# A change to a kernel

A Trainium2 kernel in raw Bass. Each change is traced through the code before it is run; then its result is given, and at the end why.

## The inputs

From the reference program:

~~~python
D_MODEL = 1024
BATCH = 1
SEQ = 2048
DEPTH = 1
N_MIXERS = 3
NORM_EPS = 1e-6
RW_HEAD = 64
RW_HEADS = D_MODEL // RW_HEAD
RW_WIDTH = RW_HEADS * RW_HEAD
RW_DECAY_RANK = 64
RW_AAA_RANK = 64
RW_VRES_RANK = 32
RW_GN_EPS = 64e-5
SSD_EXPAND = 2
SSD_WIDTH = SSD_EXPAND * D_MODEL
SSD_HEAD = 64
SSD_HEADS = SSD_WIDTH // SSD_HEAD
SSD_GROUPS = 8
SSD_STATE = 128
SSD_CONV = 4
SSD_CHUNK = 128
SSD_CONV_DIM = SSD_WIDTH + 2 * SSD_GROUPS * SSD_STATE
SB_HEAD = 64
SB_HEADS = D_MODEL // SB_HEAD
SB_WIDTH = SB_HEADS * SB_HEAD
SB_BLOCK = 128
SB_SCALE = 1.0 / math.sqrt(SB_HEAD)
MIX_WIDTH = D_MODEL
CONV_WIDTH = MIX_WIDTH // 2
ATTN_HEADS = 8
HEAD_DIM = (MIX_WIDTH - CONV_WIDTH) // ATTN_HEADS
ATTN_WIDTH = ATTN_HEADS * HEAD_DIM
CONV_K = 3
DILATED_CONFIGS = ((128, 1), (512, 4), (2048, 16))
Q_BLOCK = 128
NUM_BUCKETS = 32
MAX_DISTANCE = 1024
EPS = 1e-6
NEG = -1e30
_drawn_inputs = setup_inputs
def setup_inputs(seed=0):
    out = dict(first_inputs(seed))
    for name, value in second_inputs(seed + 1).items():
        if name != "x":
            out[name + "_2"] = value
    return out
def setup_inputs(seed=0):
    import zlib
    import numpy as np
    out = dict(_drawn_inputs(seed))
    spreads = {}
    factors = {'l0_w_up': 4.522,
     'l0_gn_b': 8.0,
     'conv_b_2': 8.0,
     'q_norm_w_2': 8.0,
     'k_norm_w_2': 8.0,
     'rel_bias_2': 3.568}
    for name, (base, spread) in spreads.items():
        noise = np.random.default_rng([zlib.crc32(name.encode()), seed]).standard_normal(out[name].shape)
        drawn = base * np.exp(spread * noise) if base else spread * noise
        out[name] = __import__('jax').numpy.asarray(drawn.astype(out[name].dtype))
    for name, factor in factors.items():
        out[name] = (out[name] * factor).astype(out[name].dtype)
    return out
~~~

## The kernel

This version passes the check below. Parts that the changes do not touch are left out, as marked.

~~~python
import math
from contextlib import ExitStack
import numpy as np
import concourse.bass as bass
from concourse import mybir
F32 = mybir.dt.float32
F16 = mybir.dt.float16
ALU = mybir.AluOpType
ACT = mybir.ActivationFunctionType
AX = mybir.AxisListType
ds = bass.ds
T = 2048
D = 1024
KT = D // 128
HALF = T // 2
HB = HALF // 512
RANK = 64
EPS = 1e-6
VEC_NAMES = ["norm1", "mu_r", "mu_k", "mu_v", "mu_g", "mu_w", "mu_a", "w0", "a0", "k_k", "k_a", "r_k",
             "gn_w", "gn_b", "norm2"]
V = {n: KT * i for i, n in enumerate(VEC_NAMES)}
NVEC = KT * len(VEC_NAMES)
DILATIONS = (1, 4, 16)
WINDOW_HALF = 64
QB = 128
BUCKETS = 32
MAX_DISTANCE = 1024
NEG = -1e30
SKEW = 383
HEADS = 8
DH = 64
OROW = HEADS * (DH + 2)
VROW = HEADS * (DH + 1)
class Semaphores:
    def __init__(self, nc, scope):
        self.nc, self.made = nc, []
        scope.callback(self.clear)
    def new(self, name):
        self.made.append(self.nc.alloc_semaphore(name))
        return self.made[-1]
    def clear(self):
        self.nc.clear_and_free_semaphores(self.made)
        self.nc.all_engine_barrier()
# ... lines 44 to 47 left out
    def __init__(self, eng, sems, per, t, ahead=1, lag=0):
        self.eng, self.sems, self.per, self.t, self.ahead, self.sent = eng, sems, per, t, ahead, {}
# ... lines 50 to 60 left out
    def need(self, name, k=None):
        self.back(0, name, k)
# ... lines 63 to 66 left out
    def did(self, ins, name, by=1):
        ins.then_inc(self.sems[name], by)
        self.firm = False
        self.sent[name] = self.sent.get(name, 0) + by
# ... lines 71 to 74 left out
def product_parts(w_hi, w_lo, x_hi, x_lo):
    return ((w_hi, x_hi), (w_hi, x_lo), (w_lo, x_hi))
def normed_projections(nc, src, h, gain, vec, w_in, proj):
    with ExitStack() as c:
        sems = Semaphores(nc, c)
        def sb(n, shape, dt=F32):
            return c.enter_context(nc.sbuf_tensor(f"pj_{n}", shape, dt))
        def sem(n):
            return sems.new(f"pj_{n}")
# ... lines 84 to 88 left out
        w_lo = sb("w_lo", [128, KT, KT, 128], F32R)
        w_hi = sb("w_hi", [128, KT, KT, 128], F32R)
        out_sb = [sb(f"out{i}", [128, QT]) for i in range(2)]
        scaled = sb("scaled", [128, QT])
        sq = [scaled, out_sb[1]]
# ... lines 94 to 100 left out
        s_diff, s_x, s_x_hi, s_x_lo, s_w_hi, s_w_lo = (sem(n) for n in ("diff", "x", "x_hi", "x_lo", "w_hi", "w_lo"))
        s_w = sem("w")
        s_mm, s_ps_free, s_sig = sem("mm"), sem("ps_free"), sem("sig")
        s_out, s_scaled = [sem(f"out{i}") for i in range(2)], sem("scaled")
        block = c.enter_context(nc.Block())
        w_cols = w_in.rearrange("(k p) n -> p k n", p=128)
        proj_rows = proj.rearrange("q (j p) t -> q p j t", p=128)
# ... lines 108 to 263 left out
        def _(act):
            def high(k, quarter, n, _):
                act.wait_ge(s_x, n + 1)
                act.copy(x_hi[quarter % 2][:, k, :], x[k % 2][:]).then_inc(s_x_hi, 1)
# ... lines 268 to 284 left out
            def body(q, r, last):
# ... lines 286 to 308 left out
                act.dma_start(proj_rows[q, :, j, t0:t0 + QT], out_sb[o][:]).then_inc(s_out[o], 16)
                if q == 1:
                    act.dma_start(proj_rows[6, :, j, t0:t0 + QT], scaled[:]).then_inc(s_scaled, 16)
            act.sem_inc(s_ps_free, 2)
            act.sem_inc(s_out[0], 16)
            act.sem_inc(s_out[1], 16)
            act.preload_act_table_set("natural_log_exp_and_others")
            for k in range(1, KT, 2):
                act.dma_start(h[:, k, tokens(0)], src[:, k, 0:QT]).then_inc(s_first[0][k], 16)
# ... lines 318 to 332 left out
            blocks(act, body)
# ... lines 334 to 485 stand in the diff
RW_N = 64
# ... lines 487 to 525 left out
class Tile:
    def __init__(self, eng, sems, per, t):
        self.eng, self.sems, self.per, self.t = eng, sems, per, t
    def need(self, name, k=None):
        per = self.per[name]
        self.eng.wait_ge(self.sems[name], self.t * per + (per if k is None else k))
    def prev(self, name, k=None):
        if self.t > 0:
            per = self.per[name]
# ... lines 535 to 541 stand in the diff
            return c.enter_context(nc.sbuf_tensor(f"rw_{n}", shape, dt))
# ... lines 543 to 557 stand in the diff
        mat_b, mat_k = ([sb(f"{n}{i}", [128, 2, KT, 128]) for i in range(2)] for n in ("mat_b", "mat_k"))
        lt_hi, lt_lo, lt_less, x16, y16, w16 = (sb(n, compact, F16) for n in ("lt_hi", "lt_lo", "lt_less", "x16", "y16",
                                                                              "w16"))
        xt32, z_sb = sb("xt32", compact), sb("z", [128, NCH, KT, RW_N])
# ... lines 562 to 573 stand in the diff
        def bc(v):
            return vec[:, V[v]:V[v] + KT].unsqueeze(2).to_broadcast(tile)
# ... lines 576 to 583 left out
        def rows(g):
            return slice(RW_N * g, RW_N * (g + 1))
# ... lines 586 to 596 left out
        def wide(a, g):
# ... lines 598 to 603 stand in the diff
        TILES = T // 128
# ... lines 605 to 611 left out
        def _(sp):
            def load(t, name, q, freed):
                if t < TILES:
                    at = Tile(sp, S, RW_PER, t)
                    for reader in freed:
                        at.prev(reader)
                    at.did(sp.dma_start(inputs[name][:], p_view[q, :, :, tokens(t)]), f"in_{name}", 16)
            def step(n, f, b):
                if n:
# ... lines 621 to 623 left out
                    sp.dma_start(v_in[n.t % 2][:], p_view[2, :, :, tokens(n.t)]).then_inc(s_in_v[n.t % 2], 16)
# ... lines 625 to 631 left out
                if f:
# ... lines 633 to 649 stand in the diff
            pool.memset(gneps[:], GN_EPS).then_inc(s_init, 1)
            pool.tensor_copy(unit16[:], const("unit", CHUNK)).then_inc(s_init, 1)
            pool.tensor_copy(seed16[:], const("merge", CHUNK)).then_inc(s_init, 1)
            pool.tensor_tensor(spread_g[:].rearrange("p j c -> p (j c)"), spread_g[:].rearrange("p j c -> p (j c)"),
# ... lines 654 to 663 stand in the diff
                    b.did(pool.tensor_tensor(bv[:], bv[:], bc("gn_b"), ALU.add), "gb")
# ... lines 665 to 679 left out
                if n:
# ... lines 681 to 684 left out
                    n.did(pool.tensor_tensor(rk[:], r_in[:], am[:], ALU.mult), "rk")
# ... lines 686 to 694 stand in the diff
                    act.copy(wide(x16, g), PS[:, XB[g], :])
                    f.did(act.copy(wide(y16, g), PS[:, YB[g], :]), "xy_sb")
            def tokens_of(f, i, dst):
# ... lines 698 to 700 left out
            def key_squares(t):
                if t < TILES:
                    at = Tile(act, S, RW_PER, t)
                    at.need("in_kkr")
                    if t >= 3:
                        Tile(act, S, RW_PER, t - 3).need("var")
                    at.did(act.activation(sq[:], kkr[:], ACT.Square), "ksq")
# ... lines 708 to 721 left out
            def step(n, f, b):
# ... lines 723 to 740 left out
                flat = csum[:].rearrange("p j (c s) -> p j c s", s=CHUNK)
# ... lines 742 to 748 left out
                if b:
                    b.need("var")
# ... lines 751 to 756 stand in the diff
                    n.did(act.activation(csum[:], csum[:], ACT.Exp, scale=DECAY), "pinv")
# ... lines 758 to 777 left out
                if n:
                    key_squares(n.t + 1)
                if f:
# ... lines 781 to 790 stand in the diff
            def masked(f, l):
# ... lines 792 to 812 left out
            def decay_sums(n, i):
                n.need("in_sw")
                J = slice(2 * i, 2 * i + 2)
                n.did(dve.tensor_tensor_scan(csum[:, J, :].rearrange("p j s -> p (j s)"), const("restart", 256),
                                             sw_in[:, J, :].rearrange("p j s -> p (j s)"), 0.0, ALU.mult, ALU.add),
                      "scan")
# ... lines 819 to 829 left out
            def m_sum(f, ci):
                f.need("m", ci + 1)
                f.did(dve.tensor_tensor(mtmp[:], bank(MB, RW_N), state(f.t, ci)[:], ALU.add), "m_add")
            def m_next(f, ci):
                f.need("m_add", ci + 1)
# ... lines 835 to 841 stand in the diff
                if f:
                    masked(f, 1)
# ... lines 844 to 850 stand in the diff
                    masked(f, 2)
                if n:
# ... lines 853 to 870 stand in the diff
                    n.need("kk")
# ... lines 872 to 890 left out
                    n.did(dve.tensor_tensor(bt[:], bt[:], kkr[:], ALU.mult), "bt")
# ... lines 892 to 899 left out
                    f.did(dve.tensor_tensor(bv[:], two(4), v_in[f.t % 2][:], ALU.mult), "bv")
# ... lines 901 to 905 left out
                    n.did(dve.tensor_tensor(kt[:], am[:], csum[:], ALU.mult), "kt")
# ... lines 907 to 926 left out
                    turn_seed(n, 1)
# ... lines 928 to 935 stand in the diff
                    last = pe.matmul(PS[P, b, 0:128], sel(j), src[:, j, :], start=j < 2, stop=j >= KT - 2,
# ... lines 937 to 962 left out
            def merges(f, l):
                for g in range(2):
                    f.need("w_sb", 2 * (l - 1) + g + 1)
                    for j in range(KT):
                        for ci in range(NCH):
                            R = chunk(ci)
                            pe.matmul(bank(XB[g], CHUNK)[R, j, :], y16[R, g, j, :], w16[R, g, j, :],
                                      start=True, stop=True, skip_group_check=True)
                    for j in range(KT):
                        for ci in range(NCH):
                            R = chunk(ci)
                            last = pe.matmul(bank(YB[g], CHUNK)[R, j, :], w16[R, g, j, :], y16[R, g, j, :],
                                             start=True, stop=True, skip_group_check=True)
                    f.did(last, "xy")
# ... lines 977 to 1077 left out
            def key_sums(t):
                if t < TILES:
                    at = Tile(pe, S, RW_PER, t)
                    at.need("ksq")
                    if t > 0:
                        at.prev("a_sb", 6)
                    at.did(sums_by_head(sq, 6), "ksum")
# ... lines 1085 to 1101 left out
            def step(n, f, b):
# ... lines 1103 to 1108 left out
                if b:
# ... lines 1110 to 1113 left out
                    b.need("u_sb1")
# ... lines 1115 to 1133 stand in the diff
                    b.did(sums_by_head(sq, 4), "var")
# ... lines 1135 to 1185 left out
                if n:
# ... lines 1187 to 1197 stand in the diff
    TILES = ATT + 4 * CB
    h2_hi, h2_lo = h2
    early_hi, early_lo = early
    with ExitStack() as c:
        sems = Semaphores(nc, c)
        def sb(scope, n, shape, dt=F32):
            return scope.enter_context(nc.sbuf_tensor(f"dm_{n}", shape, dt))
        def sem(n):
            return sems.new(f"dm_{n}")
        w = [sb(c, f"w{i}", [128, KT, 128]) for i in range(2)]
        w_hi, w_lo = (sb(c, n, [128, RING, KT, 128], F32R) for n in ("w_hi", "w_lo"))
        vec, gain, eps = sb(c, "vec", [128, 4, CB]), sb(c, "gain", [128, 2]), sb(c, "eps", [128, 1])
# ... lines 1210 to 1222 left out
        s_y, s_out = ([sem(f"{n}{k}") for k in range(KT)] for n in ("y", "out"))
# ... lines 1224 to 1228 left out
        s_vec, s_zero, s_cmm, s_gc, s_zu, s_tap, s_gb, s_sig, s_sil, s_yc, s_conv = (sem(n) for n in (
            "vec", "zero", "cmm", "gc", "zu", "tap", "gb", "sig", "sil", "yc", "conv"))
        s_gain, s_one, s_amm, s_sq, s_raw, s_ms, s_var, s_root, s_back, s_norm, s_zsig, s_gate = (sem(n) for n in (
            "gain", "one", "amm", "sq", "raw", "ms", "var", "root", "back", "norm", "zsig", "gate"))
        s_store = [[sem(f"store{i}{hv}") for hv in range(2)] for i in range(2)]
        block = c.enter_context(nc.Block())
        wo_cols, wi_cols = (a.rearrange("(k p) n -> p k n", p=128) for a in (w_out, w_in))
        src_v, res_v, dst_v = (a.rearrange("(j p) t -> p j t", p=128) for a in (src, residual, dst))
        rows = {n: qk[n].rearrange("(j p) t -> j p t", p=128) for n in range(2)}
        rows[2] = z_gate.rearrange("(j p) t -> j p t", p=128)
# ... lines 1239 to 1241 left out
        def cols(b):
            return slice(512 * b, 512 * b + 512)
# ... lines 1244 to 1296 left out
        def _(sp):
# ... lines 1298 to 1346 left out
            for k in range(KT):
                sp.wait_ge(s_out[k], 16 * NB)
# ... lines 1349 to 1352 left out
        def _(pool):
            pool.memset(ones[:], 1.0).then_inc(s_ones, 1)
            pool.memset(eps[:], EPS).then_inc(s_ones, 1)
            for b in range(NB):
                for j in range(1, KT):
# ... lines 1358 to 1361 left out
                    pool.tensor_tensor(acc[:], acc[:], sq[n % 2][:], ALU.add).then_inc(s_acc, 1)
# ... lines 1363 to 1368 stand in the diff
                    pool.memset(out[i][hv][:, :, :, DH:DH + 1], 1.0).then_inc(s_one, 1)
        @block.scalar
        def _(act):
            def weights(N):
# ... lines 1373 to 1378 left out
                act.copy(w_hi[:, slot(N)], w[N % 2][:]).then_inc(s_w_hi, 1)
            def y_high(b, k):
# ... lines 1381 to 1386 left out
                act.copy(y_hi[:, k, :], y_in(b, k)).then_inc(s_y_hi, 1)
# ... lines 1388 to 1402 left out
            def high(b, k):
                act.wait_ge(s_scaled, KT * b + k + 1)
                act.copy(h2_hi[:, k, cols(b)], x2(b, k)).then_inc(s_high, 1)
# ... lines 1406 to 1594 left out
            def low(b, k):
                dve.wait_ge(s_high, KT * b + k + 1)
                dve.tensor_tensor(h2_lo[:, k, cols(b)], x2(b, k), h2_hi[:, k, cols(b)],
                                  ALU.subtract).then_inc(s_low, 1)
# ... lines 1599 to 1729 left out
def window_attention(nc, qk_dram, v_rows, skew, s_skew, ident, partial):
    NG = len(DILATIONS)
    STEPS, TILES = window_steps()
    NS = len(STEPS)
    NV, NO = 8, 6
    with ExitStack() as c:
        sems = Semaphores(nc, c)
        def sb(n, shape, dt=F32):
            return c.enter_context(nc.sbuf_tensor(f"wa_{n}", shape, dt))
        def sem(n):
            return sems.new(f"wa_{n}")
        table = sb("table", [128, NG, HEADS, 256])
        qk = [sb(f"qk{i}", [128, CB, T]) for i in range(2)]
# ... lines 1743 to 1755 left out
        s_out = [sem(f"out{i}") for i in range(NO)]
        s_stage, s_scores, s_reduced, s_exps, s_turned, s_weights, s_values, s_copied = (
            sem(n) for n in ("stage", "scores", "reduced", "exps", "turned", "weights", "values", "copied"))
        block = c.enter_context(nc.Block())
# ... lines 1760 to 1937 left out
            def copy(t, hf):
                act.wait_ge(s_values, 4 * t + 2 * hf + 2)
                act.copy(ob[t % NO][:, 4 * hf:4 * hf + 4, 0:DH + 1],
                         O_PS[hf][:, 0:4 * (DH + 1)].rearrange("p (h e) -> p h e", e=DH + 1)).then_inc(s_copied, 1)
# ... lines 1942 to 1951 left out
def merged_output(nc, partial, z_gate, y_conv, w_out, residual, dst, ident):
    NG, NB, BANKS, RING = len(DILATIONS), T // 512, 6, 3
    with ExitStack() as c:
        sems = Semaphores(nc, c)
        def sb(n, shape, dt=F32):
            return c.enter_context(nc.sbuf_tensor(f"mo_{n}", shape, dt))
        def sem(n):
            return sems.new(f"mo_{n}")
        w_hi, w_lo = (sb(n, [128, KT, KT, 128], F32R) for n in ("w_hi", "w_lo"))
# ... lines 1961 to 1965 left out
        y2 = [sb(f"y2{i}", [128, CB, 128]) for i in range(2)]
# ... lines 1967 to 1972 left out
        s_w, s_res, s_out = ([sem(f"{n}{i}") for i in range(k)] for n, k in (("w", 2), ("res", RING), ("out", RING)))
# ... lines 1974 to 1978 left out
        block = c.enter_context(nc.Block())
        w_cols = w_out.rearrange("(k p) n -> p k n", p=128)
# ... lines 1981 to 1983 left out
        def cols(b):
            return slice(512 * b, 512 * b + 512)
# ... lines 1986 to 2056 left out
            def high(b, i):
                act.wait_ge(s_gated, 4 * b + i + 1)
                act.copy(y_hi[b % 2][:, CB:KT, quarter(i)], y2[i % 2][:]).then_inc(s_hi, 1)
# ... lines 2060 to 2081 left out
        def _(pool):
            for n in range(4 * NB):
                pool.wait_ge(s_prod, n + 1)
                pool.tensor_tensor(prod[n % 2][:, 0], prod[n % 2][:, 0], prod[n % 2][:, 1], ALU.add).then_inc(s_add, 1)
                pool.wait_ge(s_add, 2 * n + 1)
                pool.tensor_tensor(prod[n % 2][:, 0], prod[n % 2][:, 0], prod[n % 2][:, 2], ALU.add).then_inc(s_add, 1)
# ... lines 2088 to 2182 left out
            def low(b, i):
                dve.wait_ge(s_hi, 4 * b + i + 1)
                dve.tensor_tensor(y_lo[b % 2][:, CB:KT, quarter(i)], y2[i % 2][:], y_hi[b % 2][:, CB:KT, quarter(i)],
                                  ALU.subtract).then_inc(s_lo, 1)
# ... lines 2187 to 2254 left out
def build(nc, xT, vecs, gn_row, consts, w_in, w_up, a_up, w_out, w_in2, cvec, gains, rel_bias, onehot, w_out2, outT,
          dbg=None):
    NG = len(DILATIONS)
# ... lines 2258 to 2260 left out
        return nc.dram_tensor(n, shape, F32, kind="Internal").ap()
    proj, yT, x2T = dram("proj", (7, D, T)), dram("yT", (D, T)), dram("x2T", (D, T))
    y_conv, z_gate = dram("y_conv", (CW, T)), dram("z_gate", (CW, T))
    qk_dram, v_rows = dram("qk_dram", (2, CW, T)), dram("v_rows", (T, VROW))
    lines = dram("lines", (NG * HEADS, SKEW))
    skew, partial = dram("skew", (NG * HEADS, 128 * SKEW)), dram("partial", (NG, T, OROW))
    with ExitStack() as c:
        sems = Semaphores(nc, c)
        vec = c.enter_context(nc.sbuf_tensor("vec", [128, NVEC], F32))
        s_const, s_skew = sems.new("s_const"), sems.new("s_skew")
        with nc.Block() as block:
            @block.sync
            def _(sp):
                sp.dma_start(vec[:], vecs).then_inc(s_const, 16)
                sp.wait_ge(s_const, 16)
        with ExitStack() as c1:
# ... lines 2277 to 2286 stand in the diff
                    with nc.sbuf_tensor("early_lo", [128, KT, T], F32) as early_lo:
# ... lines 2288 to 2294 stand in the diff
    import concourse.bacc as bacc
# ... lines 2296 to 2300 left out
    arrays = dict(
        xT=a["x"][0].T,
        vecs=np.stack(order).reshape(-1, KT, 128).transpose(2, 0, 1).reshape(128, -1),
        gn_row=a["l0_gn_w"][None], consts=shape_constants(),
        w_in=a["l0_w_in"], w_up=a["l0_w_up"], a_up=a["l0_a_up"], w_out=a["l0_w_out"], w_in2=a["w_in_2"],
        cvec=conv.reshape(4, CB, 128).transpose(2, 0, 1),
        gains=np.stack([np.tile(a["q_norm_w_2"], 2), np.tile(a["k_norm_w_2"], 2)], 1),
        rel_bias=a["rel_bias_2"], onehot=bucket_constants(), w_out2=a["w_out_2"],
# ... lines 2309 to 2316 left out
~~~

## The check

Each version is built for the chip and then run in the instruction-level simulator with its race detector on. The run must end, and the outputs must be finite and agree with the reference within bounds. A version can fail by a data race, a semaphore race, a deadlock, NaN or inf, wrong values, a read of memory that it has not written, or a refusal by the build. The simulator fills memory that was never written with NaN and refuses most reads of bytes that still belong to an earlier tile.

## Change 1, to the kernel above

~~~diff
--- before.py
+++ after.py
@@ -334,152 +334,157 @@
             for i in range(2):
                 act.wait_ge(s_out[i], 16 * sum(out_of(n) == i for n in range(4 * PER)) + 16)
             act.wait_ge(s_scaled, 16 * PER)
-def rwkv_low_rank(nc, h, vec, w_in, w_up, a_up, proj, rel_bias, onehot, lines):
+def low_rank_buffers(nc, c):
+    def sb(n, shape, dt=F32):
+        return c.enter_context(nc.sbuf_tensor(f"lr_{n}", shape, dt))
+    lo_w, here, back = (sb(n, [128, KT, 2 * RANK]) for n in ("lo_w", "here", "back"))
+    w_hi, w_lo = ([sb(f"{n}{i}", [128, KT, 2 * RANK], F32R) for i in range(2)] for n in ("w_hi", "w_low"))
+    h_hi, h_lo = ([sb(f"{n}{i}", [128, KT, 513], F32R) for i in range(2)] for n in ("h_hi", "h_low"))
+    up = sb("up", [128, D])
+    lo = sb("lo", [128, T])
+    out = [sb(f"out{i}", [128, 2, 512]) for i in range(4)]
+    rb = sb("rb", [BUCKETS + 1, HEADS])
+    hot = sb("hot", [BUCKETS + 1, len(DILATIONS), SKEW])
+    flat = sb("flat", [HEADS, len(DILATIONS), SKEW])
+    up_ps = [c.enter_context(nc.psum_tensor(f"lr_up{i}", [128, 2, 512], F32)) for i in range(3)]
+    down_ps = [c.enter_context(nc.psum_tensor(f"lr_down{i}", [128, 512], F32)) for i in range(2)]
+    return (lo_w, here, back, w_hi, w_lo, h_hi, h_lo, up, lo, out, rb, hot, flat, up_ps, down_ps)
+def low_rank_programs(sems, buffers, h, vec, w_in, w_up, a_up, proj, rel_bias, onehot, lines):
     NB = T // 512
-    with ExitStack() as c:
-        sems = Semaphores(nc, c)
-        def sb(n, shape, dt=F32):
-            return c.enter_context(nc.sbuf_tensor(f"lr_{n}", shape, dt))
-        def sem(n):
-            return sems.new(f"lr_{n}")
-        lo_w, here, back = (sb(n, [128, KT, 2 * RANK]) for n in ("lo_w", "here", "back"))
-        w_hi, w_lo = ([sb(f"{n}{i}", [128, KT, 2 * RANK], F32R) for i in range(2)] for n in ("w_hi", "w_low"))
-        h_hi, h_lo = ([sb(f"{n}{i}", [128, KT, 513], F32R) for i in range(2)] for n in ("h_hi", "h_low"))
-        up = sb("up", [128, D])
-        lo = sb("lo", [128, T])
-        out = [sb(f"out{i}", [128, 2, 512]) for i in range(4)]
-        down_ps = [c.enter_context(nc.psum_tensor(f"lr_down{i}", [128, 512], F32)) for i in range(2)]
-        up_ps = [c.enter_context(nc.psum_tensor(f"lr_up{i}", [128, 2, 512], F32)) for i in range(3)]
-        rb = sb("rb", [BUCKETS + 1, HEADS])
-        hot = sb("hot", [BUCKETS + 1, len(DILATIONS), SKEW])
-        flat = sb("flat", [HEADS, len(DILATIONS), SKEW])
-        s_neg, s_bias, s_line, s_flat, s_lines = (sem(n) for n in ("neg", "bias", "line", "flat", "lines"))
-        s_lo_w, s_up_w = sem("lo_w"), sem("up_w")
-        s_back, s_here = sem("back"), sem("here")
-        s_w_hi, s_w_lo, s_h_hi, s_h_lo = (sem(n) for n in ("w_hi", "w_low", "h_hi", "h_low"))
-        s_down, s_lo, s_up, s_sig = (sem(n) for n in ("down", "lo", "up", "sig"))
-        s_out = [sem(f"out{i}") for i in range(4)]
-        block = c.enter_context(nc.Block())
-        w_cols = w_in.rearrange("(k p) n -> p k n", p=128)
-        proj_rows = proj.rearrange("q (j p) t -> q p j t", p=128)
-        def rows(r):
-            return slice(RANK * r, RANK * (r + 1))
-        def cols(b):
-            return slice(512 * b, 512 * b + 512)
-        @block.sync
-        def _(sp):
-            sp.dma_start(lo_w[:], w_cols[:, :, 4 * D:4 * D + 2 * RANK]).then_inc(s_lo_w, 16)
-            sp.dma_start(up[rows(0)], w_up).then_inc(s_up_w, 16)
-            sp.dma_start(up[rows(1)], a_up).then_inc(s_up_w, 16)
-            for n in range(NB * KT):
-                b, j = n // KT, n % KT
-                sp.wait_ge(s_sig, 2 * n + 2)
-                sp.dma_start(proj_rows[4:6, :, j, cols(b)].rearrange("q p t -> p q t"),
-                             out[n % 4][:]).then_inc(s_out[n % 4], 16)
-            for i in range(4):
-                sp.wait_ge(s_out[i], 16 * (NB * KT // 4))
-        @block.gpsimd
-        def _(pool):
-            pool.memset(rb[:], NEG).then_inc(s_neg, 1)
-            pool.wait_ge(s_neg, 1)
-            pool.dma_start(rb[0:BUCKETS, :], rel_bias).then_inc(s_bias, 16)
-            pool.dma_start(hot[:], onehot).then_inc(s_bias, 16)
-            pool.wait_ge(s_flat, len(DILATIONS))
-            pool.dma_start(lines.rearrange("(g n) x -> n g x", n=HEADS), flat[:]).then_inc(s_lines, 16)
-            pool.wait_ge(s_lines, 16)
-        @block.vector
-        def _(dve):
-            dve.wait_ge(s_lo_w, 16)
-            for r in range(2):
-                m = V["mu_w"] + r * KT
-                dve.tensor_tensor(back[:, :, rows(r)], lo_w[:, :, rows(r)],
-                                  vec[:, m:m + KT].unsqueeze(2).to_broadcast([128, KT, RANK]),
-                                  ALU.mult).then_inc(s_back, 1)
-            dve.wait_ge(s_back, 2)
-            dve.tensor_tensor(here[:], lo_w[:], back[:], ALU.subtract).then_inc(s_here, 1)
-            for i, weights in enumerate((back, here)):
-                dve.wait_ge(s_w_hi, i + 1)
-                dve.tensor_tensor(w_lo[i][:], weights[:], w_hi[i][:], ALU.subtract).then_inc(s_w_lo, 1)
-            for b in range(NB):
-                if b >= 2:
-                    dve.wait_ge(s_down, b - 1)
-                for k in range(KT):
-                    dve.wait_ge(s_h_hi, KT * b + k + 1)
-                    dve.tensor_tensor(h_lo[b % 2][:, k, :], h[:, k, 512 * b:512 * b + 513], h_hi[b % 2][:, k, :],
-                                      ALU.subtract).then_inc(s_h_lo, 1)
-                if b == 0:
-                    for g in range(len(DILATIONS)):
-                        dve.wait_ge(s_line, g + 1)
-                        dve.tensor_copy(flat[:, g, :], up_ps[g][0:HEADS, 0, 0:SKEW]).then_inc(s_flat, 1)
-        @block.tensor
-        def _(pe):
-            def down(b):
-                if b >= 2:
-                    pe.wait_ge(s_lo, 2 * (b - 1))
-                for k in range(KT):
-                    pe.wait_ge(s_h_lo, KT * b + k + 1)
-                    for i in range(2):
-                        parts = product_parts(w_hi[i][:, k, :], w_lo[i][:, k, :], h_hi[b % 2][:, k, i:i + 512],
-                                              h_lo[b % 2][:, k, i:i + 512])
-                        for m, (wp, hp) in enumerate(parts):
-                            last = pe.matmul(down_ps[b % 2][:], wp, hp, start=k == 0 and i == 0 and m == 0,
-                                             stop=k == KT - 1 and i == 1 and m == len(parts) - 1)
-                last.then_inc(s_down, 1)
-            def raised(b):
-                pe.wait_ge(s_lo, 2 * (b + 1))
-                for j in range(KT):
-                    n = b * KT + j
-                    if n >= 3:
-                        pe.wait_ge(s_sig, 2 * (n - 2))
-                    else:
-                        pe.wait_ge(s_flat, n + 1)
-                    for r in range(2):
-                        pe.matmul(up_ps[n % 3][:, r, :], up[rows(r), 128 * j:128 * j + 128], lo[rows(r), cols(b)],
-                                  start=True, stop=True).then_inc(s_up, 1)
-            pe.wait_ge(s_w_lo, 2)
-            down(0)
-            pe.wait_ge(s_bias, 32)
-            for g in range(len(DILATIONS)):
-                pe.matmul(up_ps[g][0:HEADS, 0, 0:SKEW], rb[:], hot[:, g, :], start=True, stop=True).then_inc(s_line, 1)
-            pe.wait_ge(s_up_w, 32)
-            for b in range(1, NB):
-                down(b)
-                raised(b - 1)
-            raised(NB - 1)
-        @block.scalar
-        def _(act):
-            def low(b):
-                act.wait_ge(s_down, b + 1)
-                act.activation(lo[rows(0), cols(b)], down_ps[b % 2][rows(0), :], ACT.Tanh).then_inc(s_lo, 1)
-                act.activation(lo[rows(1), cols(b)], down_ps[b % 2][rows(1), :], ACT.Copy).then_inc(s_lo, 1)
-            def sigmoids(b):
-                for j in range(KT):
-                    n = b * KT + j
-                    act.wait_ge(s_up, 2 * n + 2)
-                    if n >= 4:
-                        act.wait_ge(s_out[n % 4], 16 * (n // 4))
-                    for r in range(2):
-                        v = V["w0" if r == 0 else "a0"] + j
-                        act.activation(out[n % 4][:, r, :], up_ps[n % 3][:, r, :], ACT.Sigmoid,
-                                       bias=vec[:, v:v + 1]).then_inc(s_sig, 1)
-            def high(b):
-                if b >= 2:
-                    act.wait_ge(s_down, b - 1)
-                for k in range(KT):
-                    act.copy(h_hi[b % 2][:, k, :], h[:, k, 512 * b:512 * b + 513]).then_inc(s_h_hi, 1)
-            act.wait_ge(s_back, 2)
-            act.copy(w_hi[0][:], back[:]).then_inc(s_w_hi, 1)
-            act.wait_ge(s_here, 1)
-            act.copy(w_hi[1][:], here[:]).then_inc(s_w_hi, 1)
-            high(0)
-            high(1)
-            low(0)
-            for b in range(1, NB):
-                if b + 1 < NB:
-                    high(b + 1)
-                low(b)
-                sigmoids(b - 1)
-            sigmoids(NB - 1)
+    lo_w, here, back, w_hi, w_lo, h_hi, h_lo, up, lo, out, rb, hot, flat, up_ps, down_ps = buffers
+    def sem(n):
+        return sems.new(f"lr_{n}")
+    s_neg, s_bias, s_line, s_flat, s_lines = (sem(n) for n in ("neg", "bias", "line", "flat", "lines"))
+    s_lo_w, s_up_w = sem("lo_w"), sem("up_w")
+    s_back, s_here = sem("back"), sem("here")
+    s_w_hi, s_w_lo, s_h_hi, s_h_lo = (sem(n) for n in ("w_hi", "w_low", "h_hi", "h_low"))
+    s_down, s_lo, s_up, s_sig = (sem(n) for n in ("down", "lo", "up", "sig"))
+    s_out = [sem(f"out{i}") for i in range(4)]
+    w_cols = w_in.rearrange("(k p) n -> p k n", p=128)
+    proj_rows = proj.rearrange("q (j p) t -> q p j t", p=128)
+    def rows(r):
+        return slice(RANK * r, RANK * (r + 1))
+    def cols(b):
+        return slice(512 * b, 512 * b + 512)
+    def sync(sp, ahead):
+        sp.dma_start(lo_w[:], w_cols[:, :, 4 * D:4 * D + 2 * RANK]).then_inc(s_lo_w, 16)
+        sp.dma_start(up[rows(0)], w_up).then_inc(s_up_w, 16)
+        sp.dma_start(up[rows(1)], a_up).then_inc(s_up_w, 16)
+        for n in range(NB * KT):
+            b, j = n // KT, n % KT
+            sp.wait_ge(s_sig, 2 * n + 2)
+            sp.dma_start(proj_rows[4:6, :, j, cols(b)].rearrange("q p t -> p q t"),
+                         out[n % 4][:]).then_inc(s_out[n % 4], 16)
+            if n == 2 * KT - 1:
+                sp.wait_ge(s_h_lo, NB * KT)
+                for i in range(4):
+                    sp.wait_ge(s_out[i], 16 * (KT // 4))
+                ahead()
+        for i in range(4):
+            sp.wait_ge(s_out[i], 16 * (NB * KT // 4))
+    def gpsimd(pool):
+        pool.memset(rb[:], NEG).then_inc(s_neg, 1)
+        pool.wait_ge(s_neg, 1)
+        pool.dma_start(rb[0:BUCKETS, :], rel_bias).then_inc(s_bias, 16)
+        pool.dma_start(hot[:], onehot).then_inc(s_bias, 16)
+        pool.wait_ge(s_flat, len(DILATIONS))
+        pool.dma_start(lines.rearrange("(g n) x -> n g x", n=HEADS), flat[:]).then_inc(s_lines, 16)
+        pool.wait_ge(s_lines, 16)
+    def vector(dve):
+        dve.wait_ge(s_lo_w, 16)
+        for r in range(2):
+            m = V["mu_w"] + r * KT
+            dve.tensor_tensor(back[:, :, rows(r)], lo_w[:, :, rows(r)],
+                              vec[:, m:m + KT].unsqueeze(2).to_broadcast([128, KT, RANK]),
+                              ALU.mult).then_inc(s_back, 1)
+        dve.wait_ge(s_back, 2)
+        dve.tensor_tensor(here[:], lo_w[:], back[:], ALU.subtract).then_inc(s_here, 1)
+        for i, weights in enumerate((back, here)):
+            dve.wait_ge(s_w_hi, i + 1)
+            dve.tensor_tensor(w_lo[i][:], weights[:], w_hi[i][:], ALU.subtract).then_inc(s_w_lo, 1)
+        for b in range(NB):
+            if b >= 2:
+                dve.wait_ge(s_down, b - 1)
+            for k in range(KT):
+                dve.wait_ge(s_h_hi, KT * b + k + 1)
+                dve.tensor_tensor(h_lo[b % 2][:, k, :], h[:, k, 512 * b:512 * b + 513], h_hi[b % 2][:, k, :],
+                                  ALU.subtract).then_inc(s_h_lo, 1)
+            if b == 0:
+                for g in range(len(DILATIONS)):
+                    dve.wait_ge(s_line, g + 1)
+                    dve.tensor_copy(flat[:, g, :], up_ps[g][0:HEADS, 0, 0:SKEW]).then_inc(s_flat, 1)
+    def tensor(pe, between):
+        def down(b):
+            if b >= 2:
+                pe.wait_ge(s_lo, 2 * (b - 1))
+            for k in range(KT):
+                pe.wait_ge(s_h_lo, KT * b + k + 1)
+                for i in range(2):
+                    parts = product_parts(w_hi[i][:, k, :], w_lo[i][:, k, :], h_hi[b % 2][:, k, i:i + 512],
+                                          h_lo[b % 2][:, k, i:i + 512])
+                    for m, (wp, hp) in enumerate(parts):
+                        last = pe.matmul(down_ps[b % 2][:], wp, hp, start=k == 0 and i == 0 and m == 0,
+                                         stop=k == KT - 1 and i == 1 and m == len(parts) - 1)
+            last.then_inc(s_down, 1)
+        def raised(b):
+            pe.wait_ge(s_lo, 2 * (b + 1))
+            for j in range(KT):
+                n = b * KT + j
+                if n >= 3:
+                    pe.wait_ge(s_sig, 2 * (n - 2))
+                else:
+                    pe.wait_ge(s_flat, n + 1)
+                for r in range(2):
+                    pe.matmul(up_ps[n % 3][:, r, :], up[rows(r), 128 * j:128 * j + 128], lo[rows(r), cols(b)],
+                              start=True, stop=True).then_inc(s_up, 1)
+        pe.wait_ge(s_w_lo, 2)
+        down(0)
+        pe.wait_ge(s_bias, 32)
+        for g in range(len(DILATIONS)):
+            pe.matmul(up_ps[g][0:HEADS, 0, 0:SKEW], rb[:], hot[:, g, :], start=True, stop=True).then_inc(s_line, 1)
+        pe.wait_ge(s_up_w, 32)
+        for b in range(1, NB):
+            down(b)
+            raised(b - 1)
+        pe.wait_ge(s_lo, 2 * NB)
+        between()
+        raised(NB - 1)
+    def scalar(act, between):
+        def low(b):
+            act.wait_ge(s_down, b + 1)
+            act.activation(lo[rows(0), cols(b)], down_ps[b % 2][rows(0), :], ACT.Tanh).then_inc(s_lo, 1)
+            act.activation(lo[rows(1), cols(b)], down_ps[b % 2][rows(1), :], ACT.Copy).then_inc(s_lo, 1)
+        def sigmoids(b):
+            for j in range(KT):
+                n = b * KT + j
+                act.wait_ge(s_up, 2 * n + 2)
+                if n >= 4:
+                    act.wait_ge(s_out[n % 4], 16 * (n // 4))
+                for r in range(2):
+                    v = V["w0" if r == 0 else "a0"] + j
+                    act.activation(out[n % 4][:, r, :], up_ps[n % 3][:, r, :], ACT.Sigmoid,
+                                   bias=vec[:, v:v + 1]).then_inc(s_sig, 1)
+        def high(b):
+            if b >= 2:
+                act.wait_ge(s_down, b - 1)
+            for k in range(KT):
+                act.copy(h_hi[b % 2][:, k, :], h[:, k, 512 * b:512 * b + 513]).then_inc(s_h_hi, 1)
+        act.wait_ge(s_back, 2)
+        act.copy(w_hi[0][:], back[:]).then_inc(s_w_hi, 1)
+        act.wait_ge(s_here, 1)
+        act.copy(w_hi[1][:], here[:]).then_inc(s_w_hi, 1)
+        high(0)
+        high(1)
+        low(0)
+        for b in range(1, NB):
+            if b + 1 < NB:
+                high(b + 1)
+            low(b)
+            if b == NB - 1:
+                between()
+            sigmoids(b - 1)
+        sigmoids(NB - 1)
+    return sync, gpsimd, vector, tensor, scalar, s_out, s_sig
 CHUNK = 64
 NCH = 128 // CHUNK
 RW_HEADS = 16
@@ -535,7 +540,7 @@
             self.eng.wait_ge(self.sems[name], (self.t - 1) * per + (per if k is None else k))
     def did(self, ins, name, by=1):
         ins.then_inc(self.sems[name], by)
-def rwkv_recurrence(nc, proj, yT, vec, consts, gn_row, basic, lines, skew, s_skew):
+def low_rank_and_recurrence(nc, low_rank, proj, yT, vec, consts, gn_row, basic):
     with ExitStack() as c:
         sems = Semaphores(nc, c)
         def sb(n, shape, dt=F32):
@@ -543,15 +548,21 @@
         S = {n: sems.new(f"rw_{n}") for n in RW_PER}
         s_in_v = [sems.new(f"rw_in_v{i}") for i in range(2)]
         s_init, s_const = sems.new("rw_init"), sems.new("rw_const")
+        tile = [128, KT, 128]
+        mst = [sb("m0", [128, KT, RW_N])]
+        unit16, seed16 = sb("unit16", [128, CHUNK], F16), sb("seed16", [128, CHUNK], F16)
+        rk_cols, spread_g = sb("rk_cols", [128, KT, RW_N]), sb("spread_g", [64, KT // 2, 128])
+        gneps = sb("gneps", [64, 1])
+        kss, kinv, glog, ginv = (sb(n, [64, 128]) for n in ("kss", "kinv", "glog", "ginv"))
         cst = sb("cst", [128, C_TOTAL])
-        tile = [128, KT, 128]
         r_in, k_in, kkr, g_in, a_in, sw_in = (sb(n, tile) for n in ("r", "k", "kkr", "g", "a", "sw"))
         inputs = dict(r=r_in, k=k_in, kkr=kkr, g=g_in, sw=sw_in, a=a_in)
-        v_in = [sb(f"v{i}", tile) for i in range(2)]
         csum = sb("csum", tile)
         pe1 = sb("pe1", [128, KT, NCH, CHUNK + 1])
         dec = [sb(f"dec{i}", [128, KT, NCH]) for i in range(2)]
-        sq, am, bt, kt, rk, bv = (sb(n, tile) for n in ("sq", "am", "bt", "kt", "rk", "bv"))
+        sq, am, bt, rk = (sb(n, tile) for n in ("sq", "am", "bt", "rk"))
+        v_in = [sb(f"v{i}", tile) for i in range(2)]
+        kt, bv = sb("kt", tile), sb("bv", tile)
         yv = [sb(f"yv{i}", tile) for i in range(2)]
         ar = [sb(f"ar{i}", [128, KT, NCH, 128]) for i in range(2)]
         compact = [128, 2, KT, CHUNK]
@@ -562,12 +573,8 @@
         u_tok = [sb(f"u{i}", compact) for i in range(2)]
         b_tok, k_tok = sb("b_tok", tile), sb("k_tok", tile)
         v_tok = [sb(f"v_tok{i}", tile) for i in range(2)]
-        mst = [sb(f"m{i}", [128, KT, RW_N]) for i in range(4)]
+        mst += [sb(f"m{i}", [128, KT, RW_N]) for i in range(1, 4)]
         mtmp = sb("mtmp", [128, KT, RW_N])
-        unit16, seed16 = sb("unit16", [128, CHUNK], F16), sb("seed16", [128, CHUNK], F16)
-        rk_cols, spread_g = sb("rk_cols", [128, KT, RW_N]), sb("spread_g", [64, KT // 2, 128])
-        gneps = sb("gneps", [64, 1])
-        kss, kinv, glog, ginv = (sb(n, [64, 128]) for n in ("kss", "kinv", "glog", "ginv"))
         PS = c.enter_context(nc.psum_tensor("rw_ps", [128, 8, 512], F32))
         XB, YB, ZB, MB, UB = (0, 1), (2, 3), 0, 1, (2, 3)
         INITS = 7
@@ -598,6 +605,7 @@
             return a[:, g].rearrange("p j t -> p (j t)")
         def state(t, ci):
             return mst[(2 * t + ci) % 4]
+        low_sync, low_gpsimd, low_vector, low_tensor, low_scalar, s_low_out, s_low_sig = low_rank(sems)
         block = c.enter_context(nc.Block())
         p_view = proj.rearrange("q (j p) t -> q p j t", p=128)
         y_view = yT.rearrange("(j p) t -> p j t", p=128)
@@ -633,17 +641,23 @@
                     load(f.t, "g", 3, ["yout"])
                 if n:
                     load(n.t + 1, "r", 0, ["rt", "rk"])
-            sp.dma_start(cst[:], consts).then_inc(s_const, 16)
-            sp.dma_start(basic[:], consts[:, 0:256]).then_inc(s_const, 16)
-            for r in range(2):
-                sp.dma_start(spread_g[32 * r:32 * r + 32], gn_row.rearrange("a (i r c) -> a r i c", r=2, c=128)[:, r]
-                             .to_broadcast([32, KT // 2, 128])).then_inc(s_const, 16)
-            for name, q in (("kkr", 6), ("sw", 4), ("a", 5), ("k", 1), ("r", 0)):
-                load(0, name, q, [])
+            def first_loads():
+                load(0, "kkr", 6, [])
+                sp.dma_start(cst[:], consts).then_inc(s_const, 16)
+                load(0, "sw", 4, [])
+                sp.dma_start(basic[:], consts[:, 0:256]).then_inc(s_const, 16)
+                for r in range(2):
+                    sp.dma_start(spread_g[32 * r:32 * r + 32],
+                                 gn_row.rearrange("a (i r c) -> a r i c", r=2, c=128)[:, r]
+                                 .to_broadcast([32, KT // 2, 128])).then_inc(s_const, 16)
+                for name, q in (("a", 5), ("k", 1), ("r", 0)):
+                    load(0, name, q, [])
+            low_sync(sp, first_loads)
             run(sp, step)
             sp.wait_ge(S["stored"], 16 * TILES)
         @block.gpsimd
         def _(pool):
+            low_gpsimd(pool)
             pool.wait_ge(s_const, 64)
             pool.memset(pe1[:, :, :, 0:1], 1.0).then_inc(s_init, 1)
             pool.memset(mst[0][:], 0.0).then_inc(s_init, 1)
@@ -654,10 +668,6 @@
                                cst[0:64, C_AT["selectT"]:C_AT["selectT"] + D // 2], ALU.mult).then_inc(s_init, 1)
             pool.tensor_copy(rk_cols[:], vec[:, V["r_k"]:V["r_k"] + KT].unsqueeze(2)
                              .to_broadcast([128, KT, RW_N])).then_inc(s_init, 1)
-            for g in range(len(DILATIONS)):
-                heads = slice(g * HEADS, (g + 1) * HEADS)
-                pool.dma_start(skew[heads].rearrange("n (p x) -> n p x", x=SKEW),
-                               lines[heads].unsqueeze(1).to_broadcast([HEADS, 128, SKEW])).then_inc(s_skew, 16)
             def step(n, f, b):
                 if b:
                     b.need("bv")
@@ -686,9 +696,6 @@
             run(pool, step)
         @block.scalar
         def _(act):
-            act.preload_act_table_set("natural_log_exp_and_others")
-            act.wait_ge(s_const, 64)
-            act.wait_ge(s_init, INITS)
             def level(f, l):
                 for g in range(2):
                     f.need("xy", 2 * (l - 1) + g + 1)
@@ -751,6 +758,9 @@
                     b.did(act.activation(glog[:], PS[0:64, 4, 0:128], ACT.Ln, bias=gneps[:], scale=1.0 / RW_N), "glog")
                     b.need("glog")
                     b.did(act.activation(ginv[:], glog[:], ACT.Exp, scale=-0.5), "ginv")
+                if f and f.t == 0:
+                    for i in range(4):
+                        act.wait_ge(s_low_out[i], 16 * (T // 512 * KT // 4))
                 if f:
                     tokens_of(f, 0, b_tok)
                 if n:
@@ -781,10 +791,14 @@
                     half_u(f, 1)
                 if n:
                     high_part(n, f, 1)
-            key_squares(0)
+            low_scalar(act, lambda: key_squares(0))
+            act.preload_act_table_set("natural_log_exp_and_others")
+            act.wait_ge(s_const, 64)
+            act.wait_ge(s_init, INITS)
             run(act, step)
         @block.vector
         def _(dve):
+            low_vector(dve)
             dve.wait_ge(s_const, 64)
             dve.wait_ge(s_init, INITS)
             split = "p j (c s) -> p j c s"
@@ -835,7 +849,19 @@
                 f.need("dec")
                 f.did(dve.tensor_tensor(state(f.t, ci + 1)[:], mtmp[:],
                                         dec[f.t % 2][:, :, ci:ci + 1].to_broadcast([128, KT, RW_N]), ALU.mult), "m_sb")
+            def key_gains(n, f):
+                n.need("in_a")
+                if f:
+                    f.need("rk")
+                n.did(dve.scalar_tensor_tensor(am[:], a_in[:], -1.0, bc("k_a"), ALU.add, ALU.mult), "am")
+                n.need("am")
+                n.need("in_k")
+                n.did(dve.scalar_tensor_tensor(am[:], am[:], 1.0, k_in[:], ALU.add, ALU.mult), "kp")
             def step(n, f, b):
+                if n and not f:
+                    for i in range(4):
+                        decay_sums(n, i)
+                    key_gains(n, f)
                 if n:
                     n.need("ksum")
                     n.did(dve.tensor_scalar(kss[:], PS[0:64, 6, 0:128], 1e-24, None, ALU.max), "kmax")
@@ -844,7 +870,7 @@
                     a_evict(f, 3)
                 if b:
                     m_next(b, 1)
-                if n:
+                if n and f:
                     decay_sums(n, 0)
                     decay_sums(n, 1)
                 if f:
@@ -853,18 +879,13 @@
                     n.need("kspread")
                     n.need("in_kkr")
                     n.did(dve.tensor_tensor(by_pair(kkr[:]), by_pair(kkr[:]), pairs(6), ALU.mult), "kk")
-                    decay_sums(n, 2)
-                    decay_sums(n, 3)
+                    if f:
+                        decay_sums(n, 2)
+                        decay_sums(n, 3)
                 if f:
                     masked(f, 3)
-                if n:
-                    n.need("in_a")
-                    if f:
-                        f.need("rk")
-                    n.did(dve.scalar_tensor_tensor(am[:], a_in[:], -1.0, bc("k_a"), ALU.add, ALU.mult), "am")
-                    n.need("am")
-                    n.need("in_k")
-                    n.did(dve.scalar_tensor_tensor(am[:], am[:], 1.0, k_in[:], ALU.add, ALU.mult), "kp")
+                if n and f:
+                    key_gains(n, f)
                 if f:
                     masked(f, 4)
                 if n:
@@ -928,8 +949,6 @@
             run(dve, step)
         @block.tensor
         def _(pe):
-            pe.wait_ge(s_const, 64)
-            pe.wait_ge(s_init, INITS)
             def sums_by_head(src, b):
                 for j in range(KT):
                     P = slice(32 * (j % 2), 32 * (j % 2) + 32)
@@ -1115,19 +1134,19 @@
                     b.did(y_from_tokens(lambda R, g, j: u_tok[b.t % 2][R, g, j, :], mat_b[b.t % 2], False), "yu")
                 if f:
                     products(f, 2)
+                if f:
+                    merges(f, 2)
                 if n:
                     n.need("kinv")
                     n.did(spread(sel_t, kinv, 6), "kspread")
-                if f:
-                    merges(f, 2)
                 if b:
                     y_from_state(b)
                 if f:
                     products(f, 3)
+                    merges(f, 3)
                     if n:
                         n.need("kk")
                     turn(f, bt)
-                    merges(f, 3)
                 if b:
                     b.need("ysq")
                     b.need("y_sb")
@@ -1187,11 +1206,16 @@
                     key_sums(n.t + 1)
                 if f:
                     m_from_solved(f, 1)
-            key_sums(0)
+            def first_sums():
+                pe.wait_ge(s_const, 64)
+                key_sums(0)
+            low_tensor(pe, first_sums)
+            pe.wait_ge(s_low_sig, 2 * (T // 512) * KT)
+            pe.wait_ge(s_init, INITS)
             run(pe, step)
 CW = D // 2
 CB = CW // 128
-def dense_middle(nc, src, w_out, residual, dst, gain2, h2, early, w_in, cvec, y2, qk, v_rows, gains, headsum, z_gate):
+def dense_middle(nc, src, w_out, residual, dst, gain2, h2, early, w_in, cvec, y2, qk, v_rows, gains, headsum, z_gate, lines, skew, s_skew):
     NB, BANKS, RING = T // 512, 6, 3
     STEPS = NB * KT
     CONV, ATT = STEPS, STEPS + 4 * CB
@@ -1363,6 +1387,10 @@
             pool.wait_ge(s_mm, STEPS)
             pool.memset(zu[:, 0:1], 0.0).then_inc(s_zero, 1)
             pool.memset(zu[:, T + 1:T + 2], 0.0).then_inc(s_zero, 1)
+            for g in range(len(DILATIONS)):
+                heads = slice(g * HEADS, (g + 1) * HEADS)
+                pool.dma_start(skew[heads].rearrange("n (p x) -> n p x", x=SKEW),
+                               lines[heads].unsqueeze(1).to_broadcast([HEADS, 128, SKEW])).then_inc(s_skew, 16)
             for i in range(2):
                 for hv in range(2):
                     pool.wait_ge(s_store[i][hv], 16 * 6)
@@ -2277,10 +2305,12 @@
             h = c1.enter_context(nc.sbuf_tensor("h", [128, KT, T + 1], F32))
             normed_projections(nc, xT.rearrange("(k p) t -> p k t", p=128), h, vec[:, V["norm1"]:V["norm1"] + KT],
                                vec, w_in, proj)
-            rwkv_low_rank(nc, h, vec, w_in, w_up, a_up, proj, rel_bias, onehot, lines)
+            low_buffers = low_rank_buffers(nc, c1)
         basic = c.enter_context(nc.sbuf_tensor("basic", [128, 256], F32))
         ident, headsum = basic[:, 0:128], basic[:, 128:256]
-        rwkv_recurrence(nc, proj, yT, vec, consts, gn_row, basic, lines, skew, s_skew)
+        def low_rank(stage_sems):
+            return low_rank_programs(stage_sems, low_buffers, h, vec, w_in, w_up, a_up, proj, rel_bias, onehot, lines)
+        low_rank_and_recurrence(nc, low_rank, proj, yT, vec, consts, gn_row, basic)
         with ExitStack() as c3:
             with ExitStack() as c4:
                 with nc.sbuf_tensor("early_hi", [128, KT, T], F32) as early_hi:
@@ -2288,7 +2318,7 @@
                         pass
                 h2_hi, h2_lo = (c4.enter_context(nc.sbuf_tensor(n, [128, KT, T], F32R)) for n in ("h2_hi", "h2_lo"))
                 dense_middle(nc, yT, w_out, xT, x2T, vec[:, V["norm2"]:V["norm2"] + KT], (h2_hi, h2_lo),
-                             (early_hi, early_lo), w_in2, cvec, y_conv, qk_dram, v_rows, gains, headsum, z_gate)
+                             (early_hi, early_lo), w_in2, cvec, y_conv, qk_dram, v_rows, gains, headsum, z_gate, lines, skew, s_skew)
             window_attention(nc, qk_dram, v_rows, skew, s_skew, ident, partial)
         merged_output(nc, partial, z_gate, y_conv, w_out2, x2T, outT, ident)
 def kernel(**inputs):
~~~

### Trace

1. The hunks in order.
   - `rwkv_low_rank` splits into `low_rank_buffers` (SBUF; `up_ps` now before `down_ps`) and `low_rank_programs`, one function per engine, with `ahead` and `between` hooks.
   - The recurrence becomes `low_rank_and_recurrence`; `mst[0]`, `unit16`, `rk_cols`, `spread_g`, `gneps` and `kss` to `ginv` move first; `v_in`, `kt`, `bv` move after `rk`.
   - SP: loads go into `first_loads`. Pool: skew DMAs leave. ACT: `key_squares(0)` goes inside the low-rank program, and a wait on `s_low_out` is added. DVE: `key_gains`, and scans first when `n and not f`. PE: `merges(f, 2)` and `merges(f, 3)` move earlier; `first_sums`.
   - `dense_middle`: the three skew DMAs land on Pool.
   - `build`: the low buffers live in `c1`, which closes before `basic` and the recurrence buffers are made.

2. Layout. The low-rank buffers are released when `c1` closes, so the recurrence shares their bytes. With allocation as a stack, `vec` takes 480 bytes and `h` 8·2049·4 = 65568, ending at 66048. Then `lo_w`, `here`, `back` end at 78336, `w_hi`/`w_lo` at 94720, `h_hi` at 127552, `h_lo` at 160384, `up` at 164480, `lo` at 172672, `out` at 189056, and `rb`, `hot`, `flat` near 198300. The recurrence starts with `basic` at 480 and `m0` at 1504; the small buffers end near 9984. `cst` has an unprinted size. Six input tiles, `csum`, `pe1`, `dec`, `sq`, `am`, `bt`, `rk` add 49 KiB or so, so they lie mostly or wholly over `h`, unless `cst` is very large. Totals keep their old terms, so the space question does not change.

3. Does `first_loads` overwrite `h` while it is read? At n = 15 SP has `wait_ge(s_sig, 32)`, then `wait_ge(s_h_lo, NB * KT)` = 32. The 32nd `h_lo` subtract is the last DVE read of `h`, and each follows `s_h_hi`, so ACT's `high` copies are complete too. All loads come after. Pool's `memset(pe1)` and `memset(mst[0])` follow `s_const` ≥ 64, which is 16·4 from those loads (`cst`, `basic`, two `spread_g`). Ordered.

4. Do `sw` and `a` for tile 0 read `proj` rows 4 and 5 before they are stored? Tile 0 is tokens 0 to 127, block 0, stores n = 0 to 7. SP waits `s_out[i]` ≥ 16·2 = 32, two stores per slot. Four stores per slot have been issued by then, so could pieces of different DMAs make the 32? The Trainium skill (DMA page) warns that DMAs in flight on one semaphore can mix their increments. ACT, however, waits `s_out[n % 4] >= 16 * (n // 4)` before rewriting a slot, so n = 8 is issued only after 32 has been reached, and n = 4 only after 16. One store per slot is in flight; the value is exact. Later tiles load after `low_sync` has waited for 16·8 = 128 per slot.

5. Deadlock through the hooks? ACT at b = 3 has done `sigmoids(0)` and `sigmoids(1)`, giving `s_sig` 32, then `low(3)`, then `key_squares(0)`, which needs `in_kkr`. SP needs `s_sig` 32 and `s_h_lo` 32; DVE's block 3 needs `s_down` ≥ 2 and `high(3)`, issued by ACT at b = 2. `low(3)` needs `down(3)`, which PE issues before `raised(2)`. PE in `raised(2)` stalls at n = 19 on `s_sig` ≥ 34, which ACT gives after the hook. The hook needs nothing from that stall. PE then meets `s_lo` ≥ 8, `s_const`, `ksq`, and goes on to `raised(3)`. No cycle.

6. PSUM: `rw_ps` covers all eight banks. `up_ps` is allocated first, banks 0 to 5; `down_ps` has 6 and 7. `key_sums(0)` writes bank 6 while `up_ps` is still live. `pe.wait_ge(s_lo, 2 * NB)` means both `low` reads of every block are complete, so bank 6 is idle. DVE then reads bank 6 for `kss` while PE and ACT are in banks 0 to 5: different banks, which the PSUM page allows. Other recurrence matmuls wait `s_low_sig` ≥ 2·4·8 = 64, the last sigmoid's read.

7. Early SBUF writes. `sq` by ACT follows `in_kkr`, hence `h` is dead. DVE's first writes, `csum` and `am`, follow `in_sw` and `in_a`. Past `ksum`, PE has seen `s_lo` 8, thus `down(3)` is complete and `w_hi`, `w_lo`, `h_hi`, `h_lo` are dead. ACT's `pinv` comes after its whole low-rank program, and what is built from it after that too. Pool's `rk` follows `am` and `in_r`; it may reach `lo_w` or `here`, whose readers (DVE, and ACT's `w_hi` copies awaited by DVE) are behind `kp`.

8. Buffers over `up`, `lo`, `out`. `z`, `xt32`, `u_tok` start with `f`, from PE products issued after `s_low_sig` 64, so the matmuls that read `up` and `lo` are complete. `b_tok`, `k_tok`, `v_tok` lie over `out`, still read by SP's stores: ACT waits `16 * (T // 512 * KT // 4)` = 128 on each slot before `tokens_of(f, 0, b_tok)`. `v_in` itself is loaded only after SP's own 128 waits. `m1` to `m3` and `mtmp` reach `out[3]`, `rb`, `hot`, `flat`: the state update follows solved tokens, and `flat`'s DMA is behind `s_lines`, then `s_init`, which DVE awaits. Whether some unprinted line writes `k_tok` earlier cannot be shown; its printed form takes `f`.

9. INITS is 7: `pe1`, `m0`, `gneps`, `unit16`, `seed16`, `spread_g`, `rk_cols`. Still 7. PE does `key_sums(0)` without `s_init`, using `cst` columns, covered by `s_const`.

10. DVE reorder: `n and not f` occurs only at the first step; scans are four either way, and `am`/`kp` once. PE reorder: `merges(f, 2)` needs `w_sb`; DVE's `masked(f, 2)` stands before its `kspread` wait, so no cycle. `merges(f, 3)` now precedes the `kk` wait; `masked(f, 3)` follows `kk`, whose `kspread` PE has already issued. `merges` writes `XB`, `YB`, banks 0 to 3. Bank of `turn` is unprinted; its `kk` wait remains.

11. Skew DMAs: `lines` is complete by `s_lines`; `s_skew` belongs to `build` and still gets 48, before `window_attention` uses it. The later issue adds no reader in between.

12. Nothing found fails. The riskiest access is `b_tok` over `out`, closed by ACT's 128 waits; next is `key_sums(0)` in bank 6, closed by `s_lo` ≥ 8. Remaining doubt lies in unprinted lines and the size of `cst`. The forecast is a pass.

Verdict before the run: it passes the check (chance of passing: 77 in 100).

### Result

The version passed the check. It also gave the right result on a Trainium2 chip.

## Why change 1 passed

A near version failed with a data race:

~~~text
RaceCondition: Single-core race (core 0)
WRITE(rw_m0) without proper synchronization with prior op WRITE(lr_out1) which is Activation instruction #586, but this WRITE is only synchronized with Activation instructions through #580.
Prior Instruction I-6490 : ACT Activation wait:S[lr_out1]>=64 out=[dt.float32@lr_out1_set:[[1024, 128], [1, 512]]] in=[dt.float32@lr_up2_set:[[1024, 128], [1, 512]], dt.float32@vec_set+57:[[120, 128], [1, 1]], 1, 0] func=ActivationFunctionType.Sigmoid  update:S[lr_sig]++1
Current Instruction I-6094 :  PL Memset out=[dt.float32@rw_m0_set:[[512, 128], [1, 512]]] mode=Const constant=0  update:S[rw_init]++1
~~~

From that version to this one:

~~~diff
--- before.py
+++ after.py
@@ -549,13 +549,19 @@
         s_in_v = [sems.new(f"rw_in_v{i}") for i in range(2)]
         s_init, s_const = sems.new("rw_init"), sems.new("rw_const")
+        tile = [128, KT, 128]
+        mst = [sb("m0", [128, KT, RW_N])]
+        unit16, seed16 = sb("unit16", [128, CHUNK], F16), sb("seed16", [128, CHUNK], F16)
+        rk_cols, spread_g = sb("rk_cols", [128, KT, RW_N]), sb("spread_g", [64, KT // 2, 128])
+        gneps = sb("gneps", [64, 1])
+        kss, kinv, glog, ginv = (sb(n, [64, 128]) for n in ("kss", "kinv", "glog", "ginv"))
         cst = sb("cst", [128, C_TOTAL])
-        tile = [128, KT, 128]
         r_in, k_in, kkr, g_in, a_in, sw_in = (sb(n, tile) for n in ("r", "k", "kkr", "g", "a", "sw"))
         inputs = dict(r=r_in, k=k_in, kkr=kkr, g=g_in, sw=sw_in, a=a_in)
-        v_in = [sb(f"v{i}", tile) for i in range(2)]
         csum = sb("csum", tile)
         pe1 = sb("pe1", [128, KT, NCH, CHUNK + 1])
         dec = [sb(f"dec{i}", [128, KT, NCH]) for i in range(2)]
-        sq, am, bt, kt, rk, bv = (sb(n, tile) for n in ("sq", "am", "bt", "kt", "rk", "bv"))
+        sq, am, bt, rk = (sb(n, tile) for n in ("sq", "am", "bt", "rk"))
+        v_in = [sb(f"v{i}", tile) for i in range(2)]
+        kt, bv = sb("kt", tile), sb("bv", tile)
         yv = [sb(f"yv{i}", tile) for i in range(2)]
         ar = [sb(f"ar{i}", [128, KT, NCH, 128]) for i in range(2)]
@@ -568,10 +574,6 @@
         b_tok, k_tok = sb("b_tok", tile), sb("k_tok", tile)
         v_tok = [sb(f"v_tok{i}", tile) for i in range(2)]
-        mst = [sb(f"m{i}", [128, KT, RW_N]) for i in range(4)]
+        mst += [sb(f"m{i}", [128, KT, RW_N]) for i in range(1, 4)]
         mtmp = sb("mtmp", [128, KT, RW_N])
-        unit16, seed16 = sb("unit16", [128, CHUNK], F16), sb("seed16", [128, CHUNK], F16)
-        rk_cols, spread_g = sb("rk_cols", [128, KT, RW_N]), sb("spread_g", [64, KT // 2, 128])
-        gneps = sb("gneps", [64, 1])
-        kss, kinv, glog, ginv = (sb(n, [64, 128]) for n in ("kss", "kinv", "glog", "ginv"))
         PS = c.enter_context(nc.psum_tensor("rw_ps", [128, 8, 512], F32))
         XB, YB, ZB, MB, UB = (0, 1), (2, 3), 0, 1, (2, 3)
~~~

It holds because Pool's first write of `m0` lands on bytes that are already dead. After `low_gpsimd`, Pool's `pool.memset(mst[0][:], 0.0)` is held back only by `s_const` ≥ 64. Those increments come from `first_loads`, which SP issues after `s_sig` ≥ 32, `s_h_lo` ≥ 32 and two finished stores per slot. That proves `h` is dead. It proves nothing about the later use of `out`, which ACT keeps filling in `sigmoids(2)` and `sigmoids(3)`.

The near version allocated `m0` after `v_tok`, and the message shows it meeting `lr_out1`. The named Activation waits `S[lr_out1]>=64`, reads `lr_up2` and takes bias `vec_set+57`. In the code this is n = 17, r = 0 (17 % 4 = 1, 17 % 3 = 2, `V["w0"]` + 1 = 57). It runs after the `between` hook, hence beyond `s_sig` 32.

This version has `mst = [sb("m0", [128, KT, RW_N])]` first, ahead of `cst`. With stack allocation `m0` takes bytes 1504 to 3552, inside `h` (480 to 66048).

The deciding rule comes from the code and the message: a compute engine's write to a new owner of released bytes must be ordered after every access that other engines or DMAs made to those bytes for the old owner. The simulator and chip runs passed; the near version on a chip is not run.

The trace in hindsight. Steps 2 and 3 decided it: `m0` "at 1504" lies in `h`, and the loads behind `s_const` follow the last reads of `h`. 

Step 12 ranks `b_tok` as the riskiest access and leaves out `m0`, the one the near run exposes. Step 8's "`b_tok`, `k_tok`, `v_tok` lie over `out`" rests on the unprinted size of `cst`. If the other allocations match, the message bounds `cst` to roughly 5088 to 11232 bytes. `k_tok` and `v_tok` then overlap `out`, while `b_tok` may stop in `lo`. With that bound `pe1` ends below about 54020, inside `h`, which settles the doubt in step 2. Steps 8 and 10 also lean on left-out writers.

To carry over. When a stage starts inside its predecessor's released memory, place each early-written buffer in bytes and check that its wait covers the last access of the exact old buffer beneath it, not merely of some other buffer of that stage.
